# A change to a kernel

A Trainium2 kernel in raw Bass. Each change is traced through the code before it is run; then its result is given, and at the end why.

## The inputs

From the reference program:

~~~python
D_MODEL = 2048
BATCH = 1
SEQ = 256
DEPTH = 2
MIX_WIDTH = D_MODEL
EPS = 1e-6
BLOCK = 128
NEG = -1e30
SWA_WIDTH = MIX_WIDTH // 2
SWA_HEAD_DIM = 64
SWA_Q_HEADS = SWA_WIDTH // SWA_HEAD_DIM
SWA_KV_HEADS = 2
SWA_GROUP = SWA_Q_HEADS // SWA_KV_HEADS
WINDOW = 128
MLA_WIDTH = MIX_WIDTH - SWA_WIDTH
MLA_V_DIM = 128
MLA_HEADS = MLA_WIDTH // MLA_V_DIM
MLA_NOPE_DIM = 128
MLA_ROPE_DIM = 64
MLA_QK_DIM = MLA_NOPE_DIM + MLA_ROPE_DIM
Q_LORA_RANK = 384
KV_LORA_RANK = 256
ROPE_THETA = 10000.0
A_Q = SWA_Q_HEADS * SWA_HEAD_DIM
A_KV = SWA_KV_HEADS * SWA_HEAD_DIM
A_GATE = SWA_WIDTH
B_GATE = MLA_WIDTH
IN_WIDTH = A_Q + 2 * A_KV + A_GATE + Q_LORA_RANK + KV_LORA_RANK + MLA_ROPE_DIM + B_GATE
GRID_W = 64
CTX_LEN = 256
GLA_HEADS = 4
GLA_DK = 256
GLA_DV = 256
GLA_KEY_W = GLA_HEADS * GLA_DK
GLA_VAL_W = GLA_HEADS * GLA_DV
GLA_GATE_RANK = 16
GLA_TAU = 16.0
GLA_CHUNK = 64
CONV_W = D_MODEL // 2
CONV_K = 3
POOL_W = D_MODEL
POOL_WINDOWS = (2, 4, 8, 16)
LN_EPS = 1e-5
def setup_inputs(seed=0):
    out = dict(first_inputs(seed))
    for name, value in second_inputs(seed + 1).items():
        if name != "x":
            out[name + "_2"] = value
    return out
def setup_inputs(seed=0):
    import zlib
    import numpy as np
    out = dict(_drawn_inputs(seed))
    spreads = {}
    factors = {'attn_norm_g': 6.713,
     'swa_sinks': 3.79,
     'q_a_norm_g': 8.0,
     'kv_a_norm_g': 8.0,
     'final_norm_g': 2.761,
     'ctx_2': 6.278,
     'c_ctx_2': 8.0,
     'b_ada_2': 6.702,
     'w_gate_f_2': 8.0,
     'b_gate_f_2': 41.666,
     'w_gate_b_2': 8.0,
     'b_gate_b_2': 35.73,
     'gla_norm_w_2': 64.0,
     'pool_scale_2': 46.945}
    for name, (base, spread) in spreads.items():
        noise = np.random.default_rng([zlib.crc32(name.encode()), seed]).standard_normal(out[name].shape)
        drawn = base * np.exp(spread * noise) if base else spread * noise
        out[name] = jnp.asarray(drawn.astype(out[name].dtype))
    for name, factor in factors.items():
        out[name] = (out[name] * factor).astype(out[name].dtype)
    return out
~~~

## The kernel

This version passes the check below. Parts that the changes do not touch are left out, as marked.

~~~python
import concourse.bass as bass
from concourse import mybir
from contextlib import ExitStack
F32 = mybir.dt.float32
F32R = mybir.dt.float32r
ALU = mybir.AluOpType
ACT = mybir.ActivationFunctionType
AX = mybir.AxisListType
P = 128
TOK = 256
TT = TOK // P
D = 2048
KT = D // P
# ... lines 14 to 20 left out
DEPTH = 2
# ... lines 22 to 27 left out
R_KV, R_Q, R_GATE, R_CONV = 4, 2, 2, 8
R_EVEN = R_KV + R_Q + R_GATE + R_CONV
R_ODD, R_POOL = 8, 1
R_CTX0 = R_BLOCK1
R_LAT0 = R_CTX0 + R_KV
# ... lines 33 to 39 left out
G_GA, G_MIDQ, G_GB, G_MIDKV, G_OUTA, G_OUTB, G_LAYER = 4, 6, 9, 11, 15, 19, 23
G_BLOCK1 = DEPTH * G_LAYER
# ... lines 42 to 45 left out
GH, GD = 4, 256
# ... lines 47 to 66 left out
MOD_OPS = [2 * KT if both else KT for _, both in MOD_SEQ]
MOD_LAYER = sum(MOD_OPS[0:2])
MOD_COLS = [0, 2, 4, 6, 8, 9, 10, 11, 12]
MOD_UNITS = 3
OUT_PIECES = [(0, 0, 1024), (0, 1024, 1024), (1, 0, 1024), (1, 1024, 512), (1, 1536, 512)]
def at(start, size):
    return slice(start, start + size) if isinstance(start, int) else bass.ds(start, size)
class Chain:
    def __init__(self, eng, sem):
        self.eng, self.sem, self.n, self.before = eng, sem, 0, 0
# ... lines 77 to 80 left out
def build(nc, A, out):
    ctx = ExitStack()
    with ctx:
# ... lines 84 to 93 left out
        xth = sb("xth", [P, KT, TOK], F32R)
        xtl = sb("xtl", [P, KT, TOK], F32R)
        X = sb("X", [P, TT, D])
        arena = sb("arena", [P, 15360])
        mstage = sb("mstage", [P, MOD_UNITS, 2 * COLS])
        macc = sb("macc", [P, 2, 2 * COLS])
        pa = sb("pa", [P, 2304])
        tab = sb("tab", [P, 1152])
        ident = sb("ident", [P, P])
        ones = sb("ones", [P, P])
        gcols = sb("gcols", [P, DEPTH, KT + 5])
        sinks = sb("sinks", [P, DEPTH, AH])
        ccols = sb("ccols", [P, 2, KT])
        scols = sb("scols", [P, 2, KT])
        bcols = sb("bcols", [P, DEPTH, 2, KT])
        mcols = sb("mcols", [P, 3, 2 * KT])
# ... lines 110 to 112 left out
        lcols = sb("lcols", [P, 2, KT])
        st = sb("st", [P, 64])
# ... lines 115 to 119 left out
        def ar(a, *shape):
            n = 1
            for s in shape:
                n *= s
            v = arena[:, a:a + n]
            if len(shape) == 2:
                v = v.rearrange("p (a b) -> p a b", a=shape[0])
            elif len(shape) == 3:
                v = v.rearrange("p (a b c) -> p a b c", a=shape[0], b=shape[1])
            return v
# ... lines 130 to 135 left out
        krT = pa[:, 1792:2304].rearrange("p (a b) -> p a b", a=2)
        krr = pa[:, 1536:1792].rearrange("p (t j r) -> p t j r", t=TT, j=2)
# ... lines 138 to 142 left out
        Kf, Vf = (Xf[:, 2048 * k:2048 * k + 2048].rearrange("p (t n) -> p t n", t=TT) for k in range(2))
        masks, shifts = tab[:, 0:896], tab[:, 896:1152]
        Tb = [pa[:, 512 * b:512 * b + 512].rearrange("p (a b) -> p a b", a=2) for b in range(2)]
        pr = [pa[:, 384 * b:384 * b + 384] for b in range(2)]
        pt = [pa[:, 768 + 384 * b:768 + 384 * b + 384] for b in range(2)]
        rt = [ar(8192 + 512 * b, 512).rearrange("p (t h r) -> p t h r", t=TT, h=8) for b in range(4)]
        wrh, wrl = (x.rearrange("p a b -> p (a b)")[:, 0:512].rearrange("p (a b) -> p a b", a=KT) for x in (lxh, lxl))
# ... lines 150 to 160 left out
        ss, rstd = st[:, 0:2], st[:, 2:4]
        ss2, rstd2 = st[:, 4:8], st[:, 8:12]
        mx, ngm, sums, es, rden = (st[:, 12 + 4 * k:16 + 4 * k] for k in range(5))
        ss8, rstd8 = st[:, 32:40], st[:, 40:48]
        nmu, nmr = st[:, 48:50], st[:, 50:52]
# ... lines 166 to 168 left out
        psum_free = sem("psum_free")
# ... lines 170 to 179 left out
        m_full = [sem(f"mod_full{b}") for b in range(MOD_UNITS)]
# ... lines 181 to 184 left out
        def once(name):
            if name not in made:
                made[name] = sem(name)
            return made[name]
        R_G = R_LAT0 + R_KV + R_Q
        G_G = G_BLOCK1 + 2 * R_KV + R_Q
        BESIDE = 6
        HEAD_STEPS = BESIDE * SLOTS // GH
        START = HEAD_STEPS - SLOTS
        QK = [(ar(12288, 512), ar(12800, 512)), (pa[:, 0:512], pa[:, 512:1024])]
# ... lines 195 to 199 left out
        P_SB, P_PB, P_PF, P_SF = (13312 + 512 * k for k in range(4))
        SB_, PB_, PF, SF = (ar(a, 512) for a in (P_SB, P_PB, P_PF, P_SF))
# ... lines 202 to 214 left out
        def split_hi(act, R, s):
            act.wait_ge(full[s], 16 * R + 16)
            act.wait_ge(split_free, 8 * R + s + 1)
            nc.scalar.activation(wh[:, s % SPLITS].rearrange("p a b -> p (a b)"), stage[:, s % RING, :],
                                 ACT.Copy).then_inc(hi_ready, 1)
# ... lines 220 to 278 left out
        def slot(pe, n, G, kt, start, x=(xth, xtl), width=COLS):
            if start:
                pe.wait_ge(psum_free, G + 1)
# ... lines 282 to 306 left out
        def product_pairs(pe, R0, G0, pairs, turn=None, after=None):
            def group(i, b):
                pe.wait_ge(psum_free, G0 + 2 * i + b + 1)
# ... lines 310 to 339 left out
        def turn_in(pe, m, srcs, width=P):
# ... lines 341 to 343 left out
            for j, src in enumerate(srcs):
                for t in range(TT):
                    last = nc.tensor.transpose(bank[0:width, j, t * P:t * P + P], src(t), ident[:])
# ... lines 347 to 349 left out
        def turn_hi(act, link, m, dst, scale=None, bias=None):
# ... lines 351 to 353 left out
            if scale is not None:
                T = Tb[(m - 1) % 2]
                for j in range(n):
                    if bias is None:
                        ins = nc.scalar.activation(T[:, j, :], bank[:, j, :], ACT.Copy, scale=scale[j])
                    else:
                        ins = nc.scalar.activation(T[:, j, :], bank[:, j, :], ACT.Identity, scale=scale[j], bias=bias[j])
                link(ins)
                src = T
            nc.scalar.activation(dst, src[:, 0:n, :], ACT.Copy).then_inc(xh_ready, 1)
# ... lines 364 to 382 left out
        def xt_group(pe, u, src, R, G, ready=lambda m: None):
            def step(m):
                if m == 0:
                    pe.wait_ge(psum_free, G + 1)
                slot_product(pe, R, m, 0)
            return lambda: xt_pe(pe, u, src, step, ready)
        def xt_act(act, u, link, groups, scale=None, bias=None):
            for kt in groups:
                turn_hi(act, link, u.take()[1], kts(xth, kt[0]), scale and [scale(k) for k in kt], bias and [bias(k) for k in kt])
# ... lines 392 to 394 left out
        ALL_KT = [[2 * m, 2 * m + 1] for m in range(KT // 2)]
        LAT_KT = [(0, 2), (2, 2), (4, 1)]
        def stats_act_sum(act, parts, e, junk):
            a = junk
            for src, col, w in parts:
                ins = nc.scalar.activation(ar(a, w), src, ACT.Square, accum_out=col)
# ... lines 401 to 432 left out
        def _(sp):
            x = A["x"][0].rearrange("(t p) n -> p t n", p=P)
            for l in range(DEPTH):
                for p in range(N_LAYER):
                    if l == 0 and p < 4:
                        cs = slice(COLS * p, COLS * p + COLS)
# ... lines 439 to 446 left out
            with sp.Fori(R_LAT0, R_END) as r:
                load_round(sp, r - R_KV, r)
# ... lines 449 to 453 left out
        WM = A["w_mod"].rearrange("(c j) p n -> j p c n", j=KT // KPB)
        def mod_done(l, i):
            return MOD_LAYER * l + sum(MOD_OPS[0:i])
        def mod_op(dve, l, i, o, both, half=0):
            n = o // 2 if both else o
            w = 1 - o % 2 if both else half
            unit = KT * (2 * l + i) + n
            block, acc, col = mstage[:, unit % MOD_UNITS, :], macc[:, w, :], scols[:, 1 - o % 2 if both else 0, n:n + 1]
            if not both or o % 2 == 0:
                dve.wait_ge(m_full[unit % MOD_UNITS], 16 * (unit // MOD_UNITS + 1))
# ... lines 464 to 468 left out
                nc.vector.tensor_scalar(acc, block, col, None, ALU.mult).then_inc(mod_sum, 1)
            else:
                dve.wait_ge(mod_sum, mod_done(l, i) + o - (1 if both else 0))
                nc.vector.scalar_tensor_tensor(out=acc, in0=block, scalar=col, in1=acc, op0=ALU.mult,
                                               op1=ALU.add).then_inc(mod_sum, 1)
        def mod_columns(dve, n, c, scale, targets):
            dve.wait_ge(mod_summed, n + 2)
            for w, which, layer in targets:
                nc.vector.scalar_tensor_tensor(out=mcols[:, which, at(c, 8)], in0=AB[1][:, 384 + 8 * w:392 + 8 * w],
                                               scalar=1.0 if scale else 0.0,
                                               in1=bcols[:, layer].rearrange("p a b -> p (a b)")[:, at(c, 8)],
                                               op0=ALU.add, op1=ALU.add).then_inc(mod_cols, 1)
        @block.gpsimd
        def _(pool):
# ... lines 483 to 493 stand in the diff
                    if unit >= MOD_UNITS:
                        pool.wait_ge(mod_sum, done[unit - MOD_UNITS])
                    k = n % KPB
                    pool.dma_start(mstage[:, unit % MOD_UNITS, :].rearrange("p (c n) -> p c n", c=2),
                                   WM[n // KPB, :, 2 * cp:2 * cp + 2, COLS * k:COLS * k + COLS])\
                        .then_inc(m_full[unit % MOD_UNITS], 16)
                    done.append((done[-1] if done else 0) + (2 if both else 1))
        @block.scalar
        def _(act):
            link = Chain(act, act_link)
            u = Uses()
            first = [(gcols[:], A["gcols"]), (ccols[:], A["ccols"])]
            act.dma_start(ident[:], A["ident"]).then_inc(ident_loaded, 16)
# ... lines 507 to 509 left out
            def turn_plain(m):
                if m < SLOTS:
                    xt_act(act, u, link, ALL_KT[m:m + 1])
            def turn_modulated(m, which):
                if m < SLOTS:
                    xt_act(act, u, link, ALL_KT[m:m + 1], scale=lambda kt: mcols[:, which, KT + kt:KT + kt + 1],
                           bias=lambda kt: mcols[:, which, kt:kt + 1])
            def turn(name, dst, scale=None, bias=None):
                turn_hi(act, link, TURN[name], dst, scale, bias)
            def turn_x(l, m):
# ... lines 520 to 524 left out
                turn(("x", l, m), kts(xth, 2 * m), [mcols[:, 0, KT + 2 * m + j:KT + 2 * m + j + 1] for j in range(2)],
                     [mcols[:, 0, 2 * m + j:2 * m + j + 1] for j in range(2)])
            def attention_layer(l):
                N0, G0, H0, e0 = N_LAYER * l, G_LAYER * l, HEADS * l, 2 * l
                def evac(g, bank, done, dst, scale, fn=ACT.Copy, width=COLS):
# ... lines 530 to 532 left out
                    ins.then_inc(psum_free, 1)
                def evac_in(g, done, fn=ACT.Copy, bank=None):
# ... lines 535 to 546 left out
                def probs(h):
# ... lines 548 to 550 left out
                    for t in range(TT):
                        a, w = (0, 128) if t == 0 else (128, 256)
                        ins = nc.scalar.activation(pr[b][:, a:a + w], pr[b][:, a:a + w], ACT.Exp,
                                                   bias=ngm[:, 2 * b + t:2 * b + t + 1],
                                                   scale=1.0 if swa else MLA_SCALE,
                                                   accum_out=sums[:, 2 * b + t:2 * b + t + 1])
# ... lines 557 to 560 left out
                def probs_turned(h):
                    m = TURN["t", l, h]
                    act.wait_ge(tp_ready, m)
                    nc.scalar.activation(pt[h % 2], TP[(m - 1) % 2].rearrange("p a b -> p (a b)")[:, 0:384],
                                         ACT.Copy).then_inc(bank_free(m), 1)
# ... lines 566 to 571 left out
                for n in range(4, 36):
                    if n < 8:
                        turn_x(l, n)
                    if n == 10:
                        if l:
                            act.wait_ge(psum_free, G0 + 2)
# ... lines 578 to 580 left out
                        stats_act_sum(act, [(X[:, t, :], ss[:, t:t + 1], D) for t in range(TT)], e0, JUNK)
# ... lines 582 to 588 left out
                act.wait_ge(psum_free, G0 + R_QKV + 2)
# ... lines 590 to 592 left out
                for i, (a, n) in enumerate(LAT_KT):
                    if i == 1:
                        hi()
                    turn(("lat", l, i), kts(lxh, a, n), [gcols[:, l, KT + a + j:KT + a + j + 1] for j in range(n)])
# ... lines 597 to 599 left out
                for h in range(AH):
                    if h == AH - 1:
                        turn(("ya", l, 0), kts(xth, 0))
                    if h == 2:
                        act.wait_ge(tail_full, 16 * l + 16)
                        nc.scalar.activation(tailh, tail, ACT.Copy).then_inc(once("tail_hi"), 1)
# ... lines 606 to 648 left out
                for n in range(18):
# ... lines 650 to 652 left out
                    if n == 2 and l == DEPTH - 1:
                        act.wait_ge(o_done, HEADS * DEPTH)
                        act.dma_start(ar(8192, TT, D), A["ctx"][0].rearrange("(t p) n -> p t n", p=P))\
                            .then_inc(once("ctx_loaded"), 16)
                        act.dma_start(pa[:, 1024:1536], A["w_r"]).then_inc(once("wr_loaded"), 16)
# ... lines 658 to 661 left out
            act.dma_start(ar(12288, D), A["final_g"].partition_broadcast(P)).then_inc(once("row_loaded"), 16)
            act.dma_start(tab[:, :], A["gla_tab"]).then_inc(once("gla_tab"), 16)
            e = 2 * DEPTH
            def evac_to(base, pair, tile):
                def evac(i, b):
                    for t in range(TT):
                        ins = nc.scalar.activation(arena[:, at(base + pair * i + tile * t + 512 * b, 512)], L[b][:, t, :], ACT.Copy)
                    ins.then_inc(psum_free, 1)
                return evac
            def low_rank_high(n):
                act.wait_ge(once("r_ready"), n)
                for a in (0, 64):
                    ins = nc.scalar.activation(rt_split[a:a + 32, :], AB[1][0:32, 0:TOK], ACT.Copy)
                ins.then_inc(once("r_high"), 1)
            evac_ctx = evac_to(0, 2048, 1024)
            for n in range(4, 36):
                if n < 8:
                    turn_x(DEPTH, n)
                if n == 10:
                    act.wait_ge(psum_free, G_BLOCK1 + 2)
                    stats_act_sum(act, [(X[:, t, :], ss[:, t:t + 1], D) for t in range(TT)], e, 4096)
                    stats_act_root(act, rstd, e)
                hi()
                if n == 12:
                    act.wait_ge(once("wr_loaded"), 16)
                    nc.scalar.activation(wrh[:], pa[:, 1024:1536].rearrange("p (a b) -> p a b", a=KT), ACT.Copy)\
# ... lines 688 to 695 left out
                if 24 <= n < 28:
                    c = n - 24
                    act.wait_ge(once("gate_w"), 64)
                    nc.scalar.activation(gate_split[c], gate_full[:, 512 * c:512 * c + 512], ACT.Copy)\
# ... lines 700 to 706 left out
            def evac_kv(g):
                group_done(act, R_LAT0 + g)
                for t in range(TT):
                    ins = nc.scalar.activation(Xf[:, 2048 * (g // 2) + 1024 * t + 512 * (g % 2):][:, 0:512],
                                               L[g % 2][:, t, :], ACT.Copy)
                ins.then_inc(psum_free, 1)
            for m in range(SLOTS):
                hi()
                if m == 0:
                    turned(act, u.n - 1)
                    turned(act, u.n)
                    act.dma_start(pa[:, 0:256], A["tri"]).then_inc(once("tri"), 16)
                    act.wait_ge(once("x_kept"), 16)
                act.wait_ge(once("z_ready"), m + 1)
                LN = ar(4096, TT, D)[:, :, 512 * (m // 2):512 * (m // 2) + 512]
                ins = nc.scalar.activation(LN[:, m % 2, :], AB[m % 2][:, :], ACT.Abs)
                ins.then_inc(once("z_abs"), 1)
                if m % 2:
                    act.wait_ge(once("z_abs"), m + 1)
                    link(nc.scalar.activation(LN, LN, ACT.Exp, scale=-1.0))
            for k in range(4):
# ... lines 728 to 730 left out
                LN = ar(4096, TT, D)[:, :, 512 * k:512 * k + 512]
# ... lines 732 to 734 left out
            for m in range(16):
# ... lines 736 to 743 left out
                else:
                    act.wait_ge(once("state_ready"), n + 1)
                    nc.scalar.activation(ar(4096 + 512 * n, 512), AB[n % 2][:, :], ACT.Copy).then_inc(once("state_done"), 1)
# ... lines 747 to 755 left out
            split_pairs(act, split_hi, R_LAT0 + R_KV, 1, evac_to(8192, 0, 2048))
# ... lines 757 to 762 left out
            def evac_beside(g):
                group_done(act, R_G + g)
                where, a = (arena, 2048 * (g // 2)) if g < 4 else (Xf, 0)
                for t in range(TT):
                    c = a + 1024 * t + 512 * (g % 2)
                    ins = nc.scalar.activation(where[:, c:c + 512], L[g % 2][:, t, :], ACT.Copy)
                ins.then_inc(psum_free, 1)
            EVAC = {(0, 5): 0, (1, 1): 1, (2, 0): 2, (2, 5): 3, (3, 1): 4}
            assert START == 4 and len(LEVELS) + 1 == SLOTS
            for hd in range(GH):
                u.n += 2
                for n in (2, 3):
                    split_step(act, split_hi, R_G, HEAD_STEPS * hd + n)
                T = ar(12288, 1024)
                act.wait_ge(once("z_ready"), z0 + 2 * hd + 2)
                act.wait_ge(once("la_ready"), z0 + 2 * hd)
                for d in range(2):
                    ins = nc.scalar.activation(T[:, 512 * d:512 * d + 512], AB[d][:, :], ACT.Abs)
# ... lines 781 to 786 stand in the diff
                    k = 9 * hd + v
                    act.wait_ge(once("sums_ready"), k + 1)
                    if v == 0:
                        act.wait_ge(once("la_ready"), z0 + 2 * hd + 2)
                    if k:
                        act.wait_ge(once("qk_scaled"), k)
                    act_exp(EQ.rearrange("p (n w b) -> p w n b", w=2, b=b), half_pair(P_SB, 1024 + b, b))
                    act_exp(halves(EK, b)[:, :, 0, :], halves(SF, b)[:, :, 0, :])
                    act_exp(halves(EK, b)[:, :, 1, :], halves(PB_, b)[:, :, 1, :]).then_inc(once("exp_ready"), 1)
                    split_step(act, split_hi, R_G, HEAD_STEPS * hd + START + v + 2)
                    if (hd, v) in EVAC:
                        evac_beside(EVAC[hd, v])
                k = 9 * hd + 8
                act.wait_ge(once("sums_ready"), k + 1)
                act.wait_ge(once("qk_scaled"), k)
                act_exp(EQ, PF)
                act_exp(EK, SB_).then_inc(once("exp_ready"), 1)
                if hd == GH - 1:
                    split_step(act, split_hi, R_G, HEAD_STEPS * GH + 2)
                    split_step(act, split_hi, R_G, HEAD_STEPS * GH + 3)
                act.wait_ge(once("go_ready"), hd + 1)
                nc.scalar.activation(ar(8192, TT, D)[:, :, GD * hd:GD * hd + GD],
                                     AB[1][:, :].rearrange("p (t n) -> p t n", t=TT), ACT.Copy)\
                    .then_inc(once("go_done"), 1)
            e = 2 * DEPTH + 1
            act.wait_ge(once("go_done"), GH)
            stats_act_sum(act, [(ar(8192, TT, D)[:, t, GD * hd:GD * hd + GD], ss8[:, 4 * t + hd:4 * t + hd + 1], GD)
                                for t in range(TT) for hd in range(GH)], e, 12288)
            stats_act_root(act, rstd8, e)
            act.dma_start(pa[:, 0:GD], A["gla_norm_w"][0, :].partition_broadcast(P)).then_inc(once("gla_w"), 16)
# ... lines 817 to 822 left out
            def evac_ga(b):
# ... lines 824 to 827 left out
                ins.then_inc(psum_free, 1)
# ... lines 829 to 837 left out
            def row_load(layer, name, offset):
                src = A["b_ada"][layer, 2 * D:3 * D] if name == "b_ada" else A[name][layer, :]
                act.dma_start(ar(offset, D), src.partition_broadcast(P))\
                    .then_inc(once(f"{name}_row"), 16)
            row_load(0, "b_ada", 4096)
            for c, dst in enumerate((ar(14336, 1024), pa[:, 1024:2048])):
# ... lines 844 to 846 left out
            Z, gate = ar(0, TT, D), ar(4096, TT, D)
# ... lines 848 to 853 left out
            def turn_quad(q, t):
# ... lines 855 to 857 left out
                for j in range(4):
                    kt = 4 * q + j
                    ins = nc.scalar.activation(T[:, P * j:P * j + P], bank[:, P * j:P * j + P], ACT.Identity,
                                               scale=mcols[:, 2, KT + kt:KT + kt + 1], bias=mcols[:, 2, kt:kt + 1])
                link(ins)
                nc.scalar.activation(quad_of(xth, q, t), T.rearrange("p (a b) -> p a b", a=4), ACT.Copy).then_inc(xh_ready, 1)
            for n in range(4, 33):
# ... lines 865 to 870 left out
                if n == 31:
                    nc.scalar.activation(st[:, 52:53], ones[:, 0:1], ACT.Sqrt)
# ... lines 873 to 885 left out
            act.dma_start(ar(10240, D), A["pool_scale"][0, :].partition_broadcast(P)).then_inc(once("pool_row"), 16)
            ODD, POOL, OUTO = 8 * R_ODD0, 8 * R_POOL0, 8 * R_OUTO0
            for n in range(4, 68):
# ... lines 889 to 893 left out
                if n % 8 == 3 and n > 8:
                    g = (n - 11) // 8
                    slots_done(act, ODD + n - 3)
                    for t in range(TT):
                        dst = (Z if g < 4 else gate)[:, t, COLS * (g % 4):COLS * (g % 4) + COLS]
                        ins = nc.scalar.activation(dst, L[g % 2][:, t, :], ACT.Copy if g < 4 else ACT.Silu)
                    ins.then_inc(psum_free, 1)
# ... lines 901 to 914 left out
        def _(dve):
            link = Chain(dve, dve_link)
# ... lines 917 to 928 left out
            def copy_turned(name, dst, scale=None):
# ... lines 930 to 932 left out
                if name[0] == "k":
                    for j, keys in enumerate(dst):
                        for half in range(2):
                            p = slice(64 * half, 64 * half + 64)
# ... lines 937 to 942 left out
            def attention_layer(l):
                N0, G0, H0, e0 = N_LAYER * l, G_LAYER * l, HEADS * l, 2 * l
                cos, sin = rope_t[:, 0], rope_t[:, 1]
                mods = iter([(1, o, True) for o in range(2 * KT)])
# ... lines 947 to 949 left out
                def rope_k():
                    dve.wait_ge(psum_free, G0 + 2 + 2)
# ... lines 952 to 960 left out
                    link(nc.vector.tensor_tensor(t4, x1, sin, ALU.mult))
# ... lines 962 to 966 left out
                def rope_q(step):
                    if step == 0:
                        dve.wait_ge(psum_free, G0 + G_GB + 2)
# ... lines 970 to 972 left out
                    if step < 2:
                        nc.vector.tensor_tensor(rt[0][:, t], x1, cb, ALU.mult)
                        link(nc.vector.tensor_tensor(rt[1][:, t], x2, sbb, ALU.mult))
                    elif step < 4:
                        nc.vector.tensor_tensor(rt[2][:, t], x2, cb, ALU.mult)
                        link(nc.vector.tensor_tensor(rt[3][:, t], x1, sbb, ALU.mult))
# ... lines 979 to 983 left out
                def scores(h):
# ... lines 985 to 987 left out
                    link(nc.vector.scalar_tensor_tensor(out=pr[b], in0=D3 if swa else M3,
# ... lines 989 to 991 left out
                    link(nc.vector.tensor_reduce(mx[:, 2 * b + 1:2 * b + 2], pr[b][:, 128:384], AX.X, ALU.max))
# ... lines 993 to 998 left out
                def outputs(h):
# ... lines 1000 to 1002 left out
                    if h in (0, 8):
                        dve.wait_ge(psum_free, G0 + G_GA + h // 8 + 1 + 2)
                    if h == AH:
                        dve.wait_ge(psum_free, G0 + G_GB + 2 + 2)
                    dve.wait_ge(p_ready, H0 + h + 1)
                    r = rden[:, 2 * b:2 * b + 2]
                    if swa:
                        link(nc.vector.tensor_tensor(sums[:, 2 * b:2 * b + 2], sums[:, 2 * b:2 * b + 2],
                                                     es[:, 2 * b:2 * b + 2], ALU.add))
                    link(nc.vector.reciprocal(r, sums[:, 2 * b:2 * b + 2]))
# ... lines 1013 to 1018 left out
                def evac_add(half, g):
# ... lines 1020 to 1024 left out
                    ins.then_inc(psum_free, 1)
# ... lines 1026 to 1030 left out
                for n in range(4, 36):
                    if n < 8:
                        turn_x(l, n)
                    if n == 10:
                        stats_dve(dve, e0, [(0, 2, D)], ss, rstd, EPS)
# ... lines 1036 to 1114 left out
                for n in range(18):
# ... lines 1116 to 1122 left out
                    if n == 8:
                        mod_columns(dve, 2 * l + 1, 8 * l + KT, True, [(0, 1, 0), (1, 0, 0)])
# ... lines 1125 to 1129 left out
            def mod_next(k):
                i = len(MOD_BLOCK1) + k // KT
                mod_op(dve, 0, i, k % KT, False, half=i % 2)
# ... lines 1133 to 1146 left out
            for n in range(4, 36):
                if n < 8:
                    turn_x(DEPTH, n)
                if n == 10:
                    stats_dve(dve, e, [(0, 2, D)], ss, rstd, EPS)
                if n in (11, 12):
# ... lines 1153 to 1155 left out
                    nc.vector.scalar_tensor_tensor(out=X[:, t, :], in0=X[:, t, :], scalar=rstd[:, t:t + 1],
                                                   in1=ar(12288, D), op0=ALU.mult, op1=ALU.mult)\
                        .then_inc(once("x_final"), 1)
                lo()
                if n == 12:
                    dve.wait_ge(once("wr_hi"), 1)
                    nc.vector.tensor_tensor(wrl[:], pa[:, 1024:1536].rearrange("p (a b) -> p a b", a=KT),
# ... lines 1163 to 1176 left out
                if n == 30:
                    mod_columns(dve, 4, KT, True, [(0, 2, 1)])
            for n in range(SLOTS):
                lo()
                dve.wait_ge(once("z_abs"), n + 1)
                nc.vector.tensor_scalar(ar(8192, TT, D)[:, n % 2, 512 * (n // 2):512 * (n // 2) + 512], AB[n % 2][:, :], 0.0, None,
                                        ALU.min).then_inc(once("z_min"), 1)
                mod_next(24 + n)
            for k in range(4):
# ... lines 1186 to 1188 left out
                LA, LN = (ar(a, TT, D)[:, :, 512 * k:512 * k + 512] for a in (8192, 4096))
# ... lines 1190 to 1194 left out
            mod_columns(dve, 5, KT + 8, True, [(1, 2, 1)])
# ... lines 1196 to 1212 left out
            split_step(dve, split_lo, R_LAT0, 35)
            mod_next(51)
            split_pairs(dve, split_lo, R_LAT0 + R_KV, 1, None, beside=lambda i, n: mod_most(52, n))
            gates_to_rows(2)
            mod_columns(dve, 6, 0, False, [(0, 2, 1)])
            QT, KTt = ar(8192 + 1024, 512), ar(8192 + 1536, 512)
            EQ, EK = ar(8192 + 3072, 512), ar(8192 + 3584, 512)
            QM = QK[0][0]
            ATd, ATo = (pa[:, a:a + 256].rearrange("p (j i) -> p j i", j=TT) for a in (1024, 1280))
            added = once("at_added")
            for hd in range(GH):
                for n in (2, 3):
                    split_step(dve, split_lo, R_G, HEAD_STEPS * hd + n)
                for dst, sc in ((QT, GD ** -0.5), (KTt, 1.0)):
# ... lines 1227 to 1234 stand in the diff
                    nc.vector.scalar_tensor_tensor(out=dst, in0=AB[d][:, :], scalar=0.0, in1=QK[0][d],
                                                   op0=ALU.min, op1=ALU.subtract).then_inc(once("la_ready"), 1)
                for n in (4, 5):
# ... lines 1238 to 1253 stand in the diff
                    dve.wait_ge(once("lv_ready"), 8 * hd + v + 1)
                    dve.wait_ge(added, k + 1)
                    if v < len(LEVELS):
                        mk = masks[:, P * v:P * v + P].bitcast(mybir.dt.uint32).rearrange("p (a n) -> p a n", a=1)
                        nc.vector.copy_predicated(ATd, mk.to_broadcast([P, TT, P]), bank).then_inc(added, 1)
                    else:
                        nc.vector.tensor_copy(ATo, bank).then_inc(added, 1)
                for v, b in enumerate(LEVELS + [P, None]):
                    k = 9 * hd + v
                    dve.wait_ge(once("exp_ready"), k + 1)
                    qm, km = QK[v % 2]
                    if b and b < P:
                        outer = half_pair(P_PB + b, 1024 - b, b)
# ... lines 1267 to 1270 left out
                    if b:
                        dve.wait_ge(once("outer_sums"), 7 * hd + min(v, 6) + 1)
                        inner = half_pair(P_SB, 1024 + b, b)
                        nc.vector.tensor_tensor(inner, inner, edge_pair(P_SB + b, 1023, b), ALU.add)\
                            .then_inc(once("sums_ready"), 1)
# ... lines 1276 to 1279 left out
                    if b:
                        dve.wait_ge(once("sums_ready"), k + 2)
                for n in (12, 13):
                    split_step(dve, split_lo, R_G, HEAD_STEPS * hd + n)
                if hd + 1 < GH:
                    dve.wait_ge(once("go_done"), hd + 1)
            e = 2 * DEPTH + 1
            split_step(dve, split_lo, R_G, HEAD_STEPS * GH + 2)
            split_step(dve, split_lo, R_G, HEAD_STEPS * GH + 3)
            for k in range(64, 67):
                mod_next(k)
            stats_dve(dve, e, [(0, 8, GD)], ss8, rstd8, LN_EPS)
            Y = ar(8192, TT, D)
            def norm_y(k):
# ... lines 1294 to 1297 left out
                o = Y[:, t, GD * hd:GD * hd + GD]
                nc.vector.scalar_tensor_tensor(out=o, in0=o, scalar=rstd8[:, 4 * t + hd:4 * t + hd + 1],
                                               in1=pa[:, 0:GD], op0=ALU.mult, op1=ALU.mult).then_inc(once("y_normed"), 1)
            def gate_y(c):
# ... lines 1302 to 1304 left out
                cs = slice(512 * c, 512 * c + 512)
# ... lines 1306 to 1308 left out
            a_c = Kf
            def times_x(c):
                dve.wait_ge(psum_free, G_G + BESIDE + 2 + c + 1)
# ... lines 1312 to 1324 left out
            c0, c1, c2 = (pa[:, 256 + 512 * k:768 + 512 * k] for k in range(3))
            def conv(n):
                t, c = n % 2, n // 2
                cs = slice(512 * c, 512 * c + 512)
# ... lines 1329 to 1335 left out
                link(nc.vector.tensor_tensor(c1, a_c[:, t, cs], cw[1][:, cs], ALU.mult))
                link(nc.vector.tensor_tensor(c1, c1, c0, ALU.add))
                link(nc.vector.tensor_tensor(c1, c1, c2, ALU.add))
                nc.vector.tensor_tensor(Y[:, t, 1024 + 512 * c:1536 + 512 * c], c1, a_b[:, t, cs], ALU.mult)\
                    .then_inc(once("conv_done"), 1)
            def gate_a(c):
                cs = slice(512 * c, 512 * c + 512)
                dve.wait_ge(once("conv_done"), 2 * c + 2)
                dve.wait_ge(psum_free, G_G + BESIDE + 2 + c + 1 + 2)
# ... lines 1345 to 1368 left out
            c_gated = [ar(0, TT, COLS), pa[:, 0:1024].rearrange("p (t n) -> p t n", t=TT)]
            def residual(k, g, tiles=range(TT)):
                cs, c_res = slice(COLS * g, COLS * g + COLS), c_gated[k]
# ... lines 1372 to 1379 left out
                link(ins)
                for t in tiles:
                    ins = nc.vector.bn_stats(parts[:, t, g, :], X[:, t, cs])
                if g < 3:
                    ins.then_inc(psum_free, 1)
                else:
                    link(ins)
            def norm_stats(k, t):
                link(nc.vector.bn_aggr(moments[:, t, :], parts[:, t].rearrange("p g s -> p (g s)")))
# ... lines 1389 to 1397 left out
            def odd_columns():
                dve.wait_ge(once("ln_cols"), 32)
                dve.wait_ge(mod_cols, MOD_COLS[8])
                scale, shift = mcols[:, 2, KT:2 * KT], mcols[:, 2, 0:KT]
                link(nc.vector.tensor_tensor(lcols[:, 1, :], lcols[:, 1, :], scale, ALU.mult))
                nc.vector.tensor_tensor(shift, shift, lcols[:, 1, :], ALU.add).then_inc(once("odd_cols"), 1)
                nc.vector.tensor_tensor(scale, scale, lcols[:, 0, :], ALU.mult).then_inc(once("odd_cols"), 1)
            def norm_rows(i):
# ... lines 1406 to 1410 left out
                else:
                    dve.wait_ge(once("ln_b_row0"), 32)
                    dve.wait_ge(once("x_gained"), c + 1)
                    row = ar(14336 + COLS * c, COLS) if c < 2 else pa[:, 512 * c:512 * c + 512]
# ... lines 1415 to 1466 left out
            dve.sem_inc(psum_free, 1)
# ... lines 1468 to 1476 left out
            Z, gate = ar(0, TT, D), ar(4096, TT, D)
            GO = G_BLOCK1 + R_KV + R_EVEN + R_OUT
# ... lines 1479 to 1485 left out
            def evac_pool(g):
                slots_done(dve, 8 * R_POOL0 + 2 * g + 2)
                cs = slice(COLS * g, COLS * g + COLS)
                if g == 0:
                    dve.wait_ge(once("pool_row"), 16)
                    dve.wait_ge(psum_free, GO + R_ODD + 2)
                for t in range(TT):
                    ins = nc.vector.tensor_tensor(Z[:, t, cs], L[g % 2][:, t, :], ar(10240 + COLS * g, COLS), ALU.mult)
                ins.then_inc(psum_free, 1)
                dve.wait_ge(psum_free, GO + R_ODD + g + 3)
# ... lines 1496 to 1541 left out
        def _(pe):
# ... lines 1543 to 1546 left out
            pe.sem_inc(psum_free, 2)
# ... lines 1548 to 1557 left out
            ctx_tile = ar(8192, TT, D)
# ... lines 1559 to 1563 left out
            def turn_x(l, m):
# ... lines 1565 to 1568 left out
                else:
                    pe.wait_ge(psum_free, G_LAYER * (l - 1) + G_OUTB + m // 2 + 1 + 2)
                turn_rows(("x", l, m), ctx_tile if l == DEPTH else X, 2 * m)
            def attention_layer(l):
                N0, G0, H0 = N_LAYER * l, G_LAYER * l, HEADS * l
                lx = lxh, lxl
                def step(p):
                    n = N0 + p
                    if p < GB and p >= MIDQ:
# ... lines 1578 to 1585 left out
                        else:
                            pe.wait_ge(psum_free, G0 + G_MIDQ + 2 + 1)
# ... lines 1588 to 1608 left out
                def scores(h):
# ... lines 1610 to 1616 left out
                    for q, keys, o in ((0, slice(0, P), slice(0, P)), (1, slice(0, TOK), slice(P, 384))):
                        qs = slice(q * P, q * P + P)
# ... lines 1619 to 1625 left out
                def turn_probs(h):
# ... lines 1627 to 1630 left out
                    for j in range(3):
                        last = nc.tensor.transpose(flat[:, j * P:j * P + P], pr[h % 2][:, j * P:j * P + P], ident[:])
# ... lines 1633 to 1657 left out
                pe.wait_ge(psum_free, G0 + R_QKV + 2)
# ... lines 1659 to 1711 left out
                pe.wait_ge(psum_free, G0 + G_OUTA + 2)
# ... lines 1713 to 1752 left out
            def low_rank(n):
                pe.wait_ge(once("wr_ready"), 1)
                o = AB[1][0:32, 0:TOK]
                for kt in range(KT):
                    nc.tensor.matmul(o, wrh[:, kt, :], xth[:, kt, :], start=kt == 0, stop=False)
                    nc.tensor.matmul(o, wrl[:, kt, :], xth[:, kt, :], start=False, stop=False)
                    last = nc.tensor.matmul(o, wrh[:, kt, :], xtl[:, kt, :], start=False, stop=kt == KT - 1)
# ... lines 1760 to 1763 left out
            for p in range(4 * SLOTS):
# ... lines 1765 to 1769 left out
                slot(pe, 8 * R_CTX0 + p, G_BLOCK1 + g, KPB * m, m == 0)
# ... lines 1771 to 1780 left out
            def kv_step(n):
                g = n // SLOTS
                if n % SLOTS == 0:
                    pe.wait_ge(psum_free, G_BLOCK1 + R_KV + g + 1)
# ... lines 1785 to 1805 left out
            LA, KD, V = ar(8192, TT, D), ar(12288, TT, 1024), ar(2048, TT, 1024)
            for m in range(16):
                d, n = m // 8, 4 * (m // 8) + m % 4
                if m % 8 < 4:
# ... lines 1810 to 1814 left out
                    cs = slice(1024 * d + 512 * c, 1024 * d + 512 * c + 512)
                    o = AB[n % 2][:, :]
                    last = nc.tensor.matmul(o, pa[:, P * d:P * d + P], LA[:, t, cs], start=True, stop=not (d == t))
# ... lines 1818 to 1820 left out
                else:
# ... lines 1822 to 1825 left out
                    for dc in range(2):
                        for t in range(TT):
                            last = nc.tensor.matmul(AB[n % 2][:, 256 * dc:256 * dc + 256],
                                                    KD[:, t, GD * hd + P * dc:GD * hd + P * dc + P],
                                                    V[:, t, GD * hd:GD * hd + GD], start=t == 0, stop=t == 1)
# ... lines 1831 to 1833 left out
            product_pairs(pe, R_LAT0 + R_KV, G_BLOCK1 + 2 * R_KV, 1)
# ... lines 1835 to 1838 left out
            pe.wait_ge(psum_free, G_BLOCK1 + 2 * R_KV + R_Q + 2)
            QKv = [[x.rearrange("p (a b) -> p a b", a=2) for x in pair] for pair in QK]
            S = ar(4096, 8, 512)
            def gate_step(n):
                g = n // SLOTS
                if n % SLOTS == 0:
                    pe.wait_ge(psum_free, G_G + g + 1)
                slot_product(pe, R_G + g, n % SLOTS, g % 2)
            Q0, K0 = ar(8192, TT, D), Kf
            for hd in range(GH):
                for src in (Q0, K0):
                    transposes(pe, u, [lambda t, a=GD * hd + P * dc, src=src: src[:, t, a:a + P] for dc in range(2)])
                if hd:
                    pe.wait_ge(once("go_done"), hd)
                for d in range(2):
                    for dc in range(2):
                        a = GD * (hd % 2) + P * dc
# ... lines 1856 to 1863 left out
                for v in range(8):
# ... lines 1865 to 1867 left out
                    if v >= 1:
                        pe.wait_ge(once("at_added"), k)
# ... lines 1870 to 1879 left out
                pe.wait_ge(once("at_added"), k)
                ATd, ATo = (pa[:, a:a + 256].rearrange("p (j i) -> p j i", j=TT) for a in (1024, 1280))
                for t in range(TT):
                    o = AB[1][:, 256 * t:256 * t + 256]
                    vs = slice(GD * hd, GD * hd + GD)
                    nc.tensor.matmul(o, ATd[:, t, :], Vf[:, t, vs], start=True, stop=False)
                    for d, qs in enumerate(QKv[0]):
                        for dc in range(2):
                            nc.tensor.matmul(o, qs[:, dc, P * t:P * t + P], S[:, GH * d + hd, 256 * dc:256 * dc + 256],
                                             start=False, stop=False)
                    if t == 0:
                        pe.wait_ge(once("at_added"), k + 1)
                    last = nc.tensor.matmul(o, ATo[:, 1 - t, :], Vf[:, 1 - t, vs], start=False, stop=True)
                last.then_inc(once("go_ready"), 1)
            product_pairs(pe, R_G + BESIDE, G_G + BESIDE, 1)
            U, Y = Kf, ar(8192, TT, D)
# ... lines 1896 to 1921 left out
            G = G_BLOCK1 + R_KV + R_EVEN
# ... lines 1923 to 1935 left out
            G = G_BLOCK1 + R_KV + R_EVEN + R_OUT
            WIN, Z = ar(8192, 3, TT, TOK), ar(0, TT, D)
            def pool_sums(g):
                pe.wait_ge(psum_free, G + g + 1 + 2)
# ... lines 1940 to 1952 left out
            def turn_quad(q, t):
# ... lines 1954 to 1956 left out
                for j in range(4):
                    a = P * (4 * q + j)
                    last = nc.tensor.transpose(quad(m)[0][:, P * j:P * j + P], X[:, t, a:a + P], ident[:])
                last.then_inc(tp_ready, 1)
                uses.append(u.n)
            def slot_tile(s, t):
                if s == 0 and t == 0:
                    pe.wait_ge(psum_free, G + 1)
# ... lines 1965 to 2025 left out
def tables():
# ... lines 2027 to 2051 left out
    return {
        "ident": np.eye(P, dtype=f), "att_tab": att, "rope": rope, "gla_tab": gla, "tri": tri,
# ... lines 2054 to 2062 left out
def kernel(**inputs):
# ... lines 2064 to 2068 left out
    for l in range(DEPTH):
        w = a["w_in"][l]
        qa, ka, va, ga, cq, ckv, kr, gb = np.split(w, [1024, 1152, 1280, 2304, 2688, 2944, 3008], axis=1)
        pad = np.zeros((D, 64), w.dtype)
        qa = qa.reshape(D, 2, 8, AD).transpose(0, 2, 1, 3).reshape(D, AH * AD)
# ... lines 2074 to 2095 left out
    given = {
        "w_stream": np.concatenate(stream), "w_tail": np.stack(tails),
        "w_mod": np.concatenate([blocks(a["w_ada_2"][l]) for l in range(DEPTH)]),
        "w_r": columns(we[:, 2048:2080].T).transpose(0, 2, 1).reshape(P, KT * 32),
# ... lines 2100 to 2102 left out
        "bcols": columns(a["b_ada_2"].reshape(DEPTH, 3, D)[:, 0:2]), "b_ada": a["b_ada_2"],
# ... lines 2104 to 2114 left out
    A["x_kept"] = nc.dram_tensor("x_kept", (P, TT, D), F32, kind="Internal").ap()
    out = nc.dram_tensor("out_0", (1, TOK, D), F32, kind="ExternalOutput").ap()
# ... lines 2117 to 2119 left out
~~~

## The check

Each version is built for the chip and then run in the instruction-level simulator with its race detector on. The run must end, and the outputs must be finite and agree with the reference within bounds. A version can fail by a data race, a semaphore race, a deadlock, NaN or inf, wrong values, a read of memory that it has not written, or a refusal by the build. The simulator fills memory that was never written with NaN and refuses most reads of bytes that still belong to an earlier tile. The race detector takes semaphore waits and drains, with what follows from them, as order. Queue order serves between TensorE's matmuls and transposes, except in the row-tile case below; on another engine it does not order a compute instruction's write after an earlier compute instruction's read, whatever the distance. It also counts as data races, when nothing orders them, two engines on one PSUM bank and 32-partition quadrant, reads included; two matmuls from different row tiles of one tiling mode into one bank and quadrant; and two Pool instructions in which different Q7 cores both read or both write the same 16 partitions, the cores being counted from each operand's start partition. A wait on an engine's compute instruction covers its earlier compute instructions. Most reads of SBUF or PSUM bytes last written under another tensor's name are refused, padding included.

## Change 1, to the kernel above

~~~diff
--- before.py
+++ after.py
@@ -483,11 +483,31 @@
             nc.gpsimd.memset(ones[:], 1.0).then_inc(k_ready, 1)
             others = [(tab[:, 0:768], A["att_tab"]), (rope_t, A["rope"]), (bcols[:], A["bcols"]),
                       (sinks[:], A["sinks"].partition_broadcast(P)), (rcnt[:], A["rcnt"])]
+            def head_ready(hd):
+                if hd:
+                    pool.wait_ge(once("sums_ready"), 9 * hd)
+                else:
+                    pool.wait_ge(psum_free, G_BLOCK1 + 2 * R_KV + R_Q + 2)
+                nc.gpsimd.memset(SF, 0.0)
+                nc.gpsimd.memset(PB_, 0.0).then_inc(once("sums_ready"), 1)
+                if hd:
+                    pool.wait_ge(once("go_ready"), hd)
+                c = slice(GD * hd, GD * hd + GD)
+                tmp = pa[:, 1024:1536].rearrange("p (t n) -> p t n", t=TT)
+                nc.gpsimd.tensor_tensor(tmp, ar(8192, TT, D)[:, :, c], Kf[:, :, c], ALU.mult).then_inc(once("diagonal"), 1)
+                pool.wait_ge(once("diagonal_sum"), hd + 1)
+                for j in range(TT):
+                    ins = nc.gpsimd.tensor_scalar(pa[:, 1024 + P * j:1024 + P * j + P], ident[:], st[:, 54 + j:55 + j],
+                                                  2 * GD ** -0.5, ALU.mult, ALU.mult)
+                ins.then_inc(once("at_added"), 1)
             pool.wait_ge(full[3], 16)
             done = []
             for cp, both in MOD_SEQ:
                 for n in range(KT):
                     unit = len(done)
+                    if unit == 4 * KT + 64 + MOD_UNITS:
+                        for hd in range(GH):
+                            head_ready(hd)
                     if unit == MOD_UNITS:
                         for dst, src in others:
                             pool.dma_start(dst, src).then_inc(tables_loaded, 16)
@@ -781,6 +801,11 @@
                 link(ins)
                 link(nc.scalar.activation(T, T, ACT.Exp, scale=-1.0))
                 nc.scalar.activation(T, T, ACT.Ln, bias=1.0).then_inc(once("ln_ready"), 2)
+                act.wait_ge(once("diagonal"), hd + 1)
+                for j in range(TT):
+                    d = pa[:, 1024 + GD * j:1024 + GD * j + GD]
+                    ins = nc.scalar.activation(d, d, ACT.Copy, accum_out=st[:, 54 + j:55 + j])
+                ins.then_inc(once("diagonal_sum"), 1)
                 for n in (4, 5):
                     split_step(act, split_hi, R_G, HEAD_STEPS * hd + n)
                 for v, b in enumerate(LEVELS + [128]):
@@ -1227,8 +1252,6 @@
                     bank, m = u.take()
                     dve.wait_ge(tp_ready, m)
                     nc.vector.tensor_scalar(dst, bank.rearrange("p a b -> p (a b)"), sc, None, ALU.mult).then_inc(bank_free(m), 1)
-                nc.vector.memset(SF, 0.0)
-                nc.vector.memset(PB_, 0.0).then_inc(once("sums_ready"), 1)
                 for d, dst in ((0, PF), (1, SB_)):
                     n = 8 + 2 * hd + d
                     dve.wait_ge(once("ln_ready"), 8 + 2 * hd + 2)
@@ -1238,16 +1261,6 @@
                     split_step(dve, split_lo, R_G, HEAD_STEPS * hd + n)
                 dve.wait_ge(once("la_ready"), 8 + 2 * hd + 2)
                 dve.wait_ge(once("sums_ready"), 9 * hd + 1)
-                if hd:
-                    dve.wait_ge(once("go_ready"), hd)
-                for j in range(TT):
-                    c = slice(GD * hd, GD * hd + GD)
-                    link(nc.vector.scalar_tensor_tensor(out=pa[:, 1024:1024 + GD], in0=ar(8192, TT, D)[:, j, c], scalar=2 * GD ** -0.5,
-                                                        in1=Kf[:, j, c], op0=ALU.mult, op1=ALU.mult,
-                                                        accum_out=st[:, 54 + j:55 + j]))
-                for j in range(TT):
-                    ins = nc.vector.tensor_scalar(ATd[:, j, :], ident[:], st[:, 54 + j:55 + j], None, ALU.mult)
-                ins.then_inc(added, 1)
                 def masked(v):
                     k = 9 * hd + v
                     bank = AB[(v + 1) % 2][:, 0:256].rearrange("p (j i) -> p j i", j=TT)
~~~

### Trace

1. Hunks in order.
 - Pool: `head_ready(hd)` is added. It zeroes SF (arena 14848:15360) and PB_ (13824:14336) with a `sums_ready` increment, multiplies Q by K into pa 1024:1536 (`diagonal`), and writes pa 1024:1280 from `ident` and st[54:56] (`at_added`). All four heads run when `unit == 4 * KT + 64 + MOD_UNITS`, which is 131.
 - ScalarE: it waits on `diagonal`, does two in-place Copies with `accum_out=st[:, 54 + j:55 + j]`, and increments `diagonal_sum`.
 - VectorE: the two memsets go.
 - VectorE: the `go_ready` wait, the two fused multiplies and the two diagonal writes go.

2. Position in the Pool stream: can VectorE starve for modulation blocks? `mod_next(k)` uses unit 64 + k, on the reading that `4 * KT` stands for four paired operations. After the heads come `for k in range(64, 67)`, units 128 to 130. Pool issues those before `head_ready`; unit 130 needs `done[127]`, which is k = 63, in the run begun by `mod_most(52, n)` before the heads. Unit 131 would wait for `done[128]`, consumed only after the heads. Placing the work just ahead of that wait avoids the cycle, and three loaded units cover VectorE's first steps afterwards.

3. Count of `sums_ready`: one memset plus eight `if b:` increments (seven LEVELS and P), so 9 per head. Head 0 memset gives 1; head 1 waits for 9 and gives 10; head 3 waits for 27 and gives 28. Can a VectorE increment come first? VectorE keeps `dve.wait_ge(once("sums_ready"), 9 * hd + 1)` ahead of its level loop, so its next increment follows Pool's. Pool's follows 9*hd. No wait can be met by the wrong engine.

4. Do the memsets overwrite SF and PB_ while the previous head reads them? ScalarE last reads them at v = 7 (b = 128), signalling `exp_ready` at 9*hd+8. VectorE at v = 7 runs `dve.wait_ge(once("exp_ready"), k + 1)`, the same 9*hd+8, before its inner add raises `sums_ready` to 9*hd+9. The final exponentials read only PF and SB_. VectorE's outer updates stop below b = P and precede that increment. Ordered.

5. Head 0 memset: KD occupies arena 12288:14336, which meets PB_. TensorE reads KD in the state loop before the Q product, and Pool waits for `G_BLOCK1 + 2 * R_KV + R_Q + 2`, the last Q evacuation on ScalarE. That chain passes through TensorE after its KD reads. Earlier users of 14848:15360 are in unprinted lines; the removed memset hit the same bytes at nearly the same point.

6. Operands of the product. Q is `ar(8192, TT, D)[:, :, c]`: 8192:9216 and 10240:11264, clear of QT (9216) and EQ (11264). The psum_free wait covers the writes of Q and Kf. Does ScalarE overwrite Q with the head's output too early? The `go_done` copy waits for `go_ready` hd+1, which needs `at_added` at 9*hd+9, after Pool's own increment. `evac_beside(4)` at (3, 1) writes K columns 0:512, of heads 0 and 1, whose products ScalarE has already waited for.

7. Scratch size grew: the product fills pa 1024:1536, ATd and ATo both, where the old scratch used 1024:1280. Does TensorE still read ATo of the previous head? `pool.wait_ge(once("go_ready"), hd)` follows the last `ATo` matmul. For hd = 0 the old content is `w_r`, consumed before the low-rank matmuls and so before the psum_free value. QK[1] ends at pa 1024, so no overlap there. ATo is written anew at v = 7.

8. ScalarE's d slices are 1024:1280 and 1280:1536, matching tmp's t = 0 and 1. The `diagonal` wait of hd+1 also follows Pool's earlier reads of st[54:56]. Pool's `diagonal_sum` wait covers both Copies, as a wait on an engine's compute instruction covers its earlier compute instructions. Values: row sum times ident times `2 * GD ** -0.5`, the old product with the factor moved. `ident` is known to Pool through the TensorE transposes behind psum_free.

9. Count of `at_added`: Pool 1, seven predicated copies, one ATo copy, so 9. masked(0) waits for 9*hd+1, now from Pool, after `go_ready` hd, hence after 9*hd. Did that increment carry something else? TensorE at v = 1 waits `at_added` k = 9*hd+1 and writes AB[0], which VectorE had read for `la_ready`; formerly the increment was VectorE's own and covered that read. Now it does not. The level matmuls, however, read qm and km, which VectorE scales after those reads; v = 0 writes AB[1] with no `at_added` wait, so order there can come from VectorE's scaling. The exact wait is in a left-out line. ScalarE's `exp_ready` also sits behind `la_ready`, so the scaled operands cannot exist before the AB reads end.

10. The removed VectorE `go_ready` wait: the preceding head ends with `dve.wait_ge(once("go_done"), hd + 1)`, which implies it. Its `link` waits served only the removed scratch.

11. Deadlock around one head: Pool needs `sums_ready` 9*hd and `go_ready` hd, both from head hd-1; ScalarE has itself passed `go_ready` hd before head hd and then waits for `diagonal`; Pool then needs only `diagonal_sum`. The graph has no cycle.

12. Legality: every Pool operand is SBUF, since the Trainium skill's PSUM page bars GpSimd from PSUM, and all start at partition 0, so each Q7 core stays on its own partitions. The [P,1] scalar taken from `st`, used here with an immediate, is fp32. The Trainium skill's activation-table page allows the accumulator output with whichever table.

13. Weighing: no fault was followed to a failure. The riskiest access is TensorE's AB[0] write at v = 1, ordered through VectorE's scaled operands; next is the full-width scratch over ATo, closed by `pool.wait_ge(once("go_ready"), hd)`. The forecast is a pass, with remaining doubt in left-out lines.

Verdict before the run: it passes the check (chance of passing: 80 in 100).

### Result

The version passed the check. It also gave the right result on a Trainium2 chip.

## Why change 1 passed

A near version failed with a semaphore race:

~~~text
SemaphoreRace: Activation (I-2801) waits for semaphore $147 sums_ready >= 9, which can be met by DVE (I-6064) (incremented it to 9) and also by Pool (I-926) (incremented it to 10): on hardware the wait may pass after either.
~~~

From that version to this one:

~~~diff
--- before.py
+++ after.py
@@ -486,5 +486,5 @@
             def head_ready(hd):
                 if hd:
-                    pool.wait_ge(once("exp_ready"), 9 * hd - 1)
+                    pool.wait_ge(once("sums_ready"), 9 * hd)
                 else:
                     pool.wait_ge(psum_free, G_BLOCK1 + 2 * R_KV + R_Q + 2)
~~~

`sums_ready` now counts increments from two engines. Each head needs nine: Pool's memset once, and VectorE's `if b:` addition for v = 0 to 7. The weak point is the boundary between heads. ScalarE ends head 0 with `act.wait_ge(once("sums_ready"), k + 1)` at k = 8, value 9, meant for VectorE's addition at v = 7.

The near version let Pool start head 1 on `exp_ready` 9*1-1 = 8, which ScalarE raises at v = 7. VectorE's last addition waits for that same 8, so nothing ordered its increment against Pool's. Either could make the value 9. That is the message: DVE (I-6064) to 9, Pool (I-926) to 10, Activation (I-2801) waiting for 9.

Here `pool.wait_ge(once("sums_ready"), 9 * hd)` puts Pool's increment after VectorE's. In the other direction, VectorE's `dve.wait_ge(once("sums_ready"), 9 * hd + 1)` holds its first addition until Pool's memset has counted. Pool's wait also protects the memory: VectorE's increment to 9 follows its `exp_ready` 8 wait, hence ScalarE's last reads of SF and PB_. Before the change VectorE made all nine increments itself. The rule, that an increment which a wait does not count, but by which it can also be met in place of one that it counts, must be ordered after that wait or after the increments that it counts, fits the message.

The trace in hindsight. The forecast was right. Step 3 decided it: nine per head, Pool's increment after 9*hd, VectorE's next after 9*hd+1. The near version had the last of these but lacked Pool's increment after 9*hd. Step 13 nevertheless ranked the AB[0] write and the ATo scratch as riskiest and did not name the shared `sums_ready` counter there. Step 9 rests on the left-out scaling wait and TensorE's left-out definition of k; step 5 on unprinted earlier users of the SF bytes; step 2 on the unprinted `MOD_BLOCK1` length and `mod_most`. The simulator pass settles those doubts for the simulator, and the chip result was right as well.

To carry over. When one of a counter's increments moves to another engine, check that at each handover the increment is ordered after the preceding one, or after each wait that counts the preceding one and not it, by a wait on that counter or on something that follows that increment or those waits, as `go_ready` does here for `at_added`. A wait on a different semaphore that also releases the other engine's increment leaves the two unordered.
